# A change to a kernel

A Trainium2 kernel in raw Bass. Each change is traced through the code before it is run; then its result is given, and at the end why.

## The inputs

From the reference program:

~~~python
D_MODEL = 2048
BATCH = 1
SEQ = 256
DEPTH = 2
D_MIX = D_MODEL
GROUP = D_MIX // 4
MLA_HEADS = 4
MLA_NOPE = 128
MLA_ROPE = 64
MLA_V = GROUP // MLA_HEADS
MLA_QK = MLA_NOPE + MLA_ROPE
Q_LORA = 512
KV_LORA = 256
ROPE_BASE = 10000.0
ATT_BLOCK = 128
SC_WIDTH = GROUP
SC_K = 3
CF_WIDTH = GROUP
CF_K = 31
RET_HEADS = 4
RET_DV = GROUP // RET_HEADS
RET_DK = RET_DV // 2
RET_CHUNK = 128
D_FF = 5632
FFN_K = 3
PLE_DIM = 256
EPS = 1e-6
IN_SIZES = (Q_LORA, KV_LORA, MLA_ROPE,
            SC_WIDTH, SC_WIDTH, SC_WIDTH,
            CF_WIDTH, CF_WIDTH,
            RET_HEADS * RET_DK, RET_HEADS * RET_DK,
            RET_HEADS * RET_DV, RET_HEADS * RET_DV)
N_IN = sum(IN_SIZES)
F32 = jnp.float32
D_MIX_2 = D_MODEL
N_GROUPS = 4
GROUP_W = D_MIX_2 // N_GROUPS
HEAD_DIM = 128
N_HEADS = GROUP_W // HEAD_DIM
DIFF_QK_DIM = HEAD_DIM // 2
MOBA_BLOCK = 256
MOBA_TOPK = 3
MOBA_Q_CHUNK = 64
GLA_DK = HEAD_DIM // 2
GLA_DV = HEAD_DIM
GLA_RANK = 16
GLA_TAU = 16.0
Q_BLOCK = 128
def setup_inputs(seed=0):
    out = dict(first_inputs(seed))
    for name, value in second_inputs(seed + 1).items():
        if name != "x":
            out[name + "_2"] = value
    return out
def setup_inputs(seed=0):
    import zlib
    import numpy as np
    out = dict(_drawn_inputs(seed))
    spreads = {}
    factors = {'g_qa': 8.0,
     'g_kva': 8.0,
     'g_qn': 8.0,
     'g_kn': 8.0,
     'g_cf_ln': 5.729,
     'b_cf_ln': 6.252,
     'g_ret': 6.941,
     'g_ffn': 2.857,
     'g_pe': 8.0,
     'norm_g_2': 4.63,
     'fox_fb_2': 64.0,
     'diff_lam_2': 6.033,
     'diff_norm_g_2': 8.0,
     'gla_ba_2': 5.877,
     'gla_norm_g_2': 8.0,
     'final_norm_g_2': 7.635}
    for name, (base, spread) in spreads.items():
        noise = np.random.default_rng([zlib.crc32(name.encode()), seed]).standard_normal(out[name].shape)
        drawn = base * np.exp(spread * noise) if base else spread * noise
        out[name] = jnp.asarray(drawn.astype(out[name].dtype))
    for name, factor in factors.items():
        out[name] = (out[name] * factor).astype(out[name].dtype)
    return out
~~~

## The kernel

This version passes the check below. Parts that the changes do not touch are left out, as marked.

~~~python
from contextlib import ExitStack
import numpy as np
import concourse.bass as bass
from concourse import mybir
F32 = mybir.dt.float32
F32R = mybir.dt.float32r
I32 = mybir.dt.int32
ALU = mybir.AluOpType
ACT = mybir.ActivationFunctionType
AX = mybir.AxisListType.X
P = 128
T = 256
# ... lines 13 to 15 left out
L = 2
# ... lines 17 to 27 left out
LEVELS = (128, 64, 32, 16, 8, 4, 2, 1)
# ... lines 29 to 62 left out
    for half in FINE:
# ... lines 64 to 81 left out
CONST_AT, CONST_W = {}, 0
# ... lines 83 to 92 left out
def vector_places():
    at, places, n = {}, [], 0
# ... lines 95 to 101 left out
def packed_vectors(inputs):
    packed = np.zeros((P, VECTOR_COLUMNS), np.float32)
    for name, l, per, at in vector_places()[1]:
# ... lines 105 to 107 left out
        elif name in ("g_qn", "g_kn"):
            packed[:, at] = v[0:P]
            packed[:, at + 1] = np.tile(v[P:192], 2)
# ... lines 111 to 153 left out
VALUE_AT = {"gla": 4, "fox": 8, "diff": 8, "moba": 8, "ret": 4}
# ... lines 155 to 160 left out
    both = np.zeros((D, 64), np.float32)
# ... lines 162 to 174 left out
        self.first = first
# ... lines 176 to 181 left out
def _build(nc, d, out, ctx):
    def sb(name, shape, dt=F32):
        return ctx.enter_context(nc.sbuf_tensor(name, shape, dt))
# ... lines 185 to 193 left out
    ones = sb("ones", [P, P])
    eps = sb("eps", [P, 1])
# ... lines 196 to 212 left out
    inv_rms = sb("inv_rms", [P, 8])
# ... lines 214 to 217 left out
    w4 = sb("w4", [P, 4, T])
    small = sb("small", [P, T])
    small2 = sb("small2", [P, T])
# ... lines 221 to 230 left out
    ctx.enter_context(nc.sbuf_tensor("rest_of_y", [P, 48 * T - 2 * GC * 2 * T], F32))
    bank = [ctx.enter_context(nc.psum_tensor(f"bank{b}", [P, 512], F32)) for b in range(4)]
    pS = ctx.enter_context(nc.psum_tensor("pS", [P, 512], F32))
    pT = ctx.enter_context(nc.psum_tensor("pT", [P, 512], F32))
    pO = ctx.enter_context(nc.psum_tensor("pO", [P, 512], F32))
    pX = ctx.enter_context(nc.psum_tensor("pX", [P, 512], F32))
    aux = [pS, pT, pO, pX]
    sems = {}
    def S(name):
        if name not in sems:
            sems[name] = ctx.enter_context(nc.semaphore(name))
        return sems[name]
    def C(name, a=0, b=None):
        at, w = CONST_AT[name]
        return cst[:, at + a:at + (w if b is None else b)]
    col_at = vector_places()[0]
    def col(name, l, k=0):
        at = col_at[name, l] + k
        return cols[:, at:at + 1]
# ... lines 250 to 350 left out
    def _(pool):
        pool.memset(ones[:], 1.0).then_inc(S("pool_const"), 1)
        pool.memset(zeros[:], 0.0).then_inc(S("pool_const"), 1)
        pool.memset(eps[:], EPS).then_inc(S("pool_const"), 1)
# ... lines 355 to 358 left out
        def square_sum(final, chunks=DC):
# ... lines 360 to 365 left out
            for c in range(chunks):
# ... lines 367 to 372 left out
                if c:
                    pool.wait_ge(S("pool_sq"), done["sq"])
                    ins = pool.tensor_tensor(sqacc[:], sqacc[:], sqtmp[:], ALU.add)
                    if c < chunks - 1:
                        ins.then_inc(S("pool_add"), 1)
                        done["add"] += 1
                    else:
                        ins.then_inc(S("square_sum"), 1)
# ... lines 381 to 417 left out
        for l in range(L):
            for c in range(2):
                for i in range(4):
# ... lines 421 to 424 left out
                    for u in range(2):
                        decay = level_decays[n % 2][:, u, :]
                        pool.tensor_tensor(w4[:, 2 * u, :], z[:, 2 + c, :], decay, ALU.mult)
                        ins = pool.tensor_tensor(w4[:, 2 * u + 1, :], z[:, c, :], decay, ALU.mult)
                    ins.then_inc(S("level_ready"), 1)
# ... lines 430 to 439 left out
    def _(pe):
        cnt = {}
        def nth(name):
            cnt[name] = cnt.get(name, 0) + 1
            return cnt[name]
        def high_first(key, h_base, order, middle):
# ... lines 446 to 448 left out
            for u in range(2):
# ... lines 450 to 454 left out
                for k in chunks:
# ... lines 456 to 458 left out
                    pe.matmul(b[:, 0:T], whi[:, n % RAW, w], r.src[:, k, 0:T], start=k == chunks[0], stop=False,
                              skip_group_check=True)
                    pe.matmul(b[:, 0:T], wlo[:, n % RAW, w], r.src[:, k, 0:T], start=False, stop=k == chunks[-1],
                              skip_group_check=True)
# ... lines 463 to 472 left out
        def run(key, operand=None, beside=None, base=None, free=None, order=None, high=None, middle=None):
# ... lines 474 to 476 left out
            for i, j in groups(pe, r, 0):
# ... lines 478 to 493 left out
                for at in range(r.kt):
# ... lines 495 to 497 left out
                    if opening and at % 4 == 0:
                        pe.wait_ge(*((S("lo_ready"), 1) if at == 12 else (S("lo_part"), at // 4 + 1)))
# ... lines 500 to 519 left out
        def value_slab(r, g):
# ... lines 521 to 524 left out
            for kk in range(4):
                k, w = 4 * g + kk, slice(4 * P * kk, 4 * P * kk + 4 * P)
                if kk == 2:
                    at = by_first[r.first]
# ... lines 529 to 536 left out
        def norm_column(first):
            pe.wait_ge(S("evac"), first + 1)
            for t in range(2):
                last = pe.matmul(pX[:, t:t + 1], rms[:, t * P:(t + 1) * P], ones[:, 0:1], start=True, stop=True,
                                 skip_group_check=True)
            last.then_inc(S("column_sum"), 1)
        def both_units(l):
            r = by["pe", l]
            for u in range(2):
                n = r.first + u
                pe.wait_ge(S("lo_ready"), n + 1)
                for p in range(4):
# ... lines 549 to 551 left out
                    for o in range(2):
                        dst = b[:, o * T:(o + 1) * T]
                        for k in range(2):
                            w = slice(8 * P * k + P * (2 * p + o), 8 * P * k + P * (2 * p + o + 1))
                            pe.matmul(dst, whi[:, n % RAW, w], r.src[:, k, 0:T], start=k == 0, stop=False,
                                      skip_group_check=True)
                            pe.matmul(dst, whi[:, n % RAW, w], r.src[:, k, T:2 * T], start=False, stop=False,
                                      skip_group_check=True)
                            last = pe.matmul(dst, wlo[:, n % RAW, w], r.src[:, k, 0:T], start=False, stop=k == 1,
                                             skip_group_check=True)
                    last.then_inc(S("slab_done" if p == 3 else "pe_out"), 1)
        def norm_sum():
# ... lines 564 to 571 left out
            pe.matmul(pX[:, 0:T], ones[:], sqacc[:], start=True, stop=True).then_inc(S("norm_sum"), 1)
# ... lines 573 to 579 left out
        def pair_unit(key, banks, free):
# ... lines 581 to 584 left out
            for p in range(outs // 2):
                pe.wait_ge(*free[p])
                b = bank_of(r, banks[p])
                for o in range(2):
                    dst = b[:, o * T:(o + 1) * T]
                    for k in range(r.kt):
                        w = slice(r.m * k + P * (2 * p + o), r.m * k + P * (2 * p + o + 1))
                        pe.matmul(dst, whi[:, n % RAW, w], r.src[:, k, 0:T], start=k == 0, stop=False,
                                  skip_group_check=True)
                        pe.matmul(dst, whi[:, n % RAW, w], r.src[:, k, T:2 * T], start=False, stop=False,
                                  skip_group_check=True)
                        last = pe.matmul(dst, wlo[:, n % RAW, w], r.src[:, k, 0:T], start=False, stop=k == r.kt - 1,
                                         skip_group_check=True)
# ... lines 598 to 612 left out
        def key_sums(l):
            pe.wait_ge(S("key_sq"), l + 1)
            for t in range(2):
                tok = slice(t * P, (t + 1) * P)
                pe.matmul(pX[:, 4 * t:4 * t + 4], z[0:64, 6, tok], ones[0:64, 0:4], start=True, stop=False,
                          skip_group_check=True)
# ... lines 619 to 650 left out
        def ret_scores(l, h):
            half = slice(64 * (h % 2), 64 * (h % 2) + 64)
# ... lines 653 to 657 left out
            pe.matmul(pT[:, T:384], rk[:, P:T], rq[:, P:T], start=False, stop=True,
                      skip_group_check=True).then_inc(S("ret_scores"), 1)
# ... lines 660 to 668 left out
        def score_halves(q, kk):
            pe.wait_ge(S("masked"), cnt["scores"])
            cnt["scores"] += 2
            for a, b, q0, w in ((0, P, 0, P), (P, 3 * P, P, T)):
                for u, to in enumerate((pS, pX)):
                    half = slice(64 * u, 64 * u + 64)
# ... lines 675 to 683 left out
        def fox_scores(h, q, kk, l):
# ... lines 685 to 688 left out
            for a, b, q0, w in ((0, P, 0, P), (P, 3 * P, P, T)):
                pe.matmul(pS[:, a:b], q[:, q0:q0 + P], kk[:, 0:w], start=True, stop=False)
                last = pe.matmul(pS[:, a:b], fox_cum[:, q0:q0 + P], fox_keys[:, h, 0:w], start=False, stop=True)
            last.then_inc(S("scores"), 1)
        def turn_values(chunk, to):
            nth("values")
            for e in range(2):
                for b in range(2):
                    last = pe.transpose(to[:, (2 * e + b) * P:(2 * e + b + 1) * P], z[:, chunk + e, b * P:(b + 1) * P],
                                        C("ident"))
            last.then_inc(S("values_turned"), 1)
        def weighted(chunk, values):
# ... lines 701 to 703 left out
            if nth("weighted") > 1:
                pe.wait_ge(S("o_taken"), cnt["weighted"] - 1)
            pe.matmul(pO[:, 0:T], z[:, chunk, 0:P], probT[:, 0:T], start=True, stop=False)
            pe.matmul(pO[:, P:T], z[:, chunk, P:T], probT[:, T:384], start=False, stop=True).then_inc(S("head_pv"), 1)
        def decay_logits(l):
            pe.wait_ge(S("evac"), by["misc", l].first + 1)
            pe.wait_ge(S("tables_in"), 32)
            pe.wait_ge(S("norm_column"), L + l + 1)
            for c in range(2):
                last = pe.matmul(pX[:, c * T:(c + 1) * T], wa2[:, l, c * P:(c + 1) * P], small[0:16, :],
                                 start=c == 0, stop=True, skip_group_check=True)
            last.then_inc(S("decay_logits"), 1)
        def gla_levels(l, c, i):
            if i == 0:
# ... lines 718 to 721 left out
                for to in (pS, pT):
                    pe.matmul(to[:, 0:384], zeros[:, 0:P], zeros[:], start=True, stop=True, skip_group_check=True)
            pe.wait_ge(S("level_ready"), 8 * l + 4 * c + i + 1)
            for v in (2 * i, 2 * i + 1, 8)[0:3 if i == 3 else 2]:
                half = (LEVELS + (0,))[v]
                for e in range(2):
                    ke, qe = w4[64 * e:64 * e + 64, 2 * (v % 2), :], w4[64 * e:64 * e + 64, 2 * (v % 2) + 1, :]
                    if half == 0:
                        ke, qe = z[64 * e:64 * e + 64, 2 + c, :], z[64 * e:64 * e + 64, c, :]
                    coarse, fine = (pS, pT)[e], (pX, pO)[e]
                    if half >= 32:
                        for s in range(0, T, 2 * half):
                            kk, row = s // P, s % P
                            c0 = s + half if kk == 0 else T + s + half - P
                            last = pe.matmul(coarse[row:row + half, c0:c0 + half], ke[:, s:s + half],
                                             qe[:, s + half:s + 2 * half], start=False, stop=True,
                                             skip_group_check=True)
                    else:
                        f = FINE.index(half)
                        for s in range(0, T, 32):
                            kk, row = s // P, s % P
                            c0 = f * 64 + kk * 32
                            last = pe.matmul(fine[row:row + 32, c0:c0 + 32], ke[:, s:s + 32], qe[:, s:s + 32],
                                             start=True, stop=True, skip_group_check=True)
            last.then_inc(S("level_done"), 1)
        def gla_weighted(l, c):
            pe.wait_ge(S("gla_soft"), 2 * (2 * l + c + 1))
            pe.wait_ge(S("gla_mid"), 2 * l + c + 1)
            for e in range(2):
                v, p = z[:, 4 + 2 * c + e, :], soft[:, e, :]
                left, right = ((pS, pT), (pX, pO))[e]
                pe.matmul(left[:, 384:512], v[:, 0:P], p[:, 0:P], start=True, stop=True, skip_group_check=True)
                pe.matmul(right[:, 384:512], v[:, 0:P], p[:, P:T], start=True, stop=False, skip_group_check=True)
                last = pe.matmul(right[:, 384:512], v[:, P:T], p[:, T:384], start=False, stop=True,
                                 skip_group_check=True)
            last.then_inc(S("gla_pv"), 1)
# ... lines 758 to 774 stand in the diff
                if l == 0:
                    pe.wait_ge(S("const_in"), 16)
                lora_sums(l, 0)
            if s == 19:
                pe.wait_ge(S("values"), 2 * l + 2)
                pe.wait_ge(S("evac"), by["kv", l].first + 3)
                turn_halves(vtok[:, P:T], [z[:, 4, :], z[:, 5, :]], pS)
# ... lines 782 to 786 left out
        def behind_first(l, s):
# ... lines 788 to 794 left out
            if s == 9:
                spread([(pX[:, c * P:(c + 1) * P], c) for c in range(4)])
            if s == 13:
                pe.wait_ge(S("turn_gains"), l + 1)
                pe.wait_ge(S("evac"), by["zkr", l].first + 1)
                turn_halves(vtok[:, 0:P], [small[:]], pO)
            if s == 16:
                key_sums(l)
                pe.wait_ge(S("unit_taken"), 4 * l + 3)
                turn_values(12, pS)
                pe.wait_ge(S("evac"), kv + 1)
                turn_values(14, pT)
            if s == 18:
                spread([((pX, pX, pO, pO)[h][:, (h % 2) * T + t * P:(h % 2) * T + (t + 1) * P], 4 * t + h)
# ... lines 809 to 811 left out
            if 20 <= s < 24:
                h = s - 20
                half = slice(64 * (h % 2), 64 * (h % 2) + 64)
                pe.wait_ge(S("query_turned"), l + 1)
                scores([(z[:, h, :], z[:, 8 + h, :]), (z[half, 4 + h // 2, :], z[half, 6 + h // 2, :])],
                       (S("keys_scaled"), l + 1))
            if s in (23, 24):
# ... lines 819 to 821 left out
                if s == 24:
                    pe.wait_ge(S("rope_done"), 2 * l + 1)
                turn_halves(C("rot_mla"), [z[:, first, :], z[:, first + 1, :]], pX)
            if 27 <= s < 31:
# ... lines 826 to 835 stand in the diff
            if s == 39:
                spread([(pX[:, c * P:(c + 1) * P], c) for c in range(2)])
        def within_slab(l, s):
            if s == 24:
# ... lines 840 to 848 left out
        def after_slab(l, s):
# ... lines 850 to 852 left out
                decay_logits(l)
            if 13 <= s < 17:
                gla_levels(l, 0, s - 13)
            if 18 <= s < 22:
# ... lines 857 to 864 stand in the diff
                fox_scores(s - 24, z[:, 8 + s - 24, :], z[:, 12 + s - 24, :], l)
            if s in (33, 35, 37, 39):
                weighted(28 + (s - 33) // 2, (S("evac"), by["moba", l].first))
            if s in (30, 32, 34, 36):
                h = (s - 30) // 2
                pe.wait_ge(S("rope_pair"), 8 * l + (2 if h < 2 else 4))
# ... lines 871 to 878 stand in the diff
                h = s - 45
                scores([(z[:, h, :], z[:, 4 + h, :])], (S("rope_pair"), 8 * l + 8))
        pe.wait_ge(S("pool_const"), 4)
        hbase = 0
        for l in range(L):
# ... lines 884 to 911 left out
        for l in range(L):
# ... lines 913 to 919 left out
        for t in range(2):
            pe.matmul((pS, pT)[t][:, 0:1], sqacc[:, t * P:(t + 1) * P], ones[:, 0:1], start=True, stop=False,
                      skip_group_check=True)
        pe.wait_ge(S("last_square"), 1)
        for t in range(2):
            last = pe.matmul((pS, pT)[t][:, 0:1], w4[:, 0, t * P:(t + 1) * P], ones[:, 0:1], start=False, stop=True,
                             skip_group_check=True)
        last.then_inc(S("last_sums"), 1)
        pe.wait_ge(S("last_inverse"), 1)
        for t in range(2):
            last = pe.matmul(pX[:, t * P:(t + 1) * P], inv_rms[:, t:t + 1].to_broadcast([P, P]), C("ident"),
                             start=True, stop=True, skip_group_check=True)
        last.then_inc(S("last_spread"), 1)
    @block.scalar
    def _(act):
        cnt, tapping = {}, []
        def nth(name):
            cnt[name] = cnt.get(name, 0) + 1
            return cnt[name]
        def link(ins):
            k = nth("link")
            ins.then_inc(S("act_order"), 1)
# ... lines 942 to 980 left out
        def take_column():
            act.wait_ge(S("column_sum"), nth("column"))
            act.activation(inv_col[:], pX[:, 0:2], ACT.Copy, scale=1.0 / P).then_inc(S("norm_column"), 1)
        def value_out(r):
# ... lines 985 to 988 left out
            act.wait_ge(S("norm_column"), cnt["column"])
            for t in range(2):
                heads = bank_of(r, n0 + t)[:].rearrange("p (h e) -> p h e", h=4)
                last = act.activation(z[:, chunk:chunk + 4, t * P:(t + 1) * P], heads, ACT.Copy,
                                      scale=inv_col[:, t:t + 1])
            last.then_inc(S("evac"), 4)
        def root(dst, src, mean):
            act.activation(dst, src, ACT.Sqrt, scale=mean, bias=eps[:]).then_inc(S("root"), 1)
        def norm():
            act.wait_ge(S("norm_sum"), nth("norm"))
            act.activation(rms[:], pX[:, 0:T], ACT.Sqrt, scale=1.0 / D, bias=eps[:]).then_inc(S("rms"), 1)
# ... lines 1000 to 1004 left out
        def x_hi(g, l, name, base, lo=0, hi=DC, handed=None):
            for c in range(lo, hi):
# ... lines 1007 to 1011 left out
                act.activation(H[:, c, 0:T], x[:, c, :], ACT.Copy, scale=col(g, l, c)).then_inc(S("h_hi"), 1)
        def exp_rows(unit):
            k = nth("exp")
            act.wait_ge(S("row_max"), k)
            for b, (lo, hi) in enumerate(((0, P), (P, 384))):
                last = act.activation(soft[:, unit, lo:hi], soft[:, unit, lo:hi], ACT.Exp,
                                      bias=stat[:, 4 * unit + b:4 * unit + b + 1],
                                      accum_out=stat[:, 4 * unit + 2 + b:4 * unit + 3 + b])
            last.then_inc(S("exp"), 1)
        def take_values(chunk, frm):
            act.wait_ge(S("values_turned"), nth("values"))
            act.activation(z[:, chunk:chunk + 2, :].rearrange("p a t -> p (a t)"), frm[:], ACT.Copy).then_inc(S("values"), 1)
        def take_head_probs():
            act.wait_ge(S("probs_turned"), nth("take"))
            act.wait_ge(S("head_pv"), nth("v") - 1)
            act.activation(probT[:], pT[:, 0:384], ACT.Copy).then_inc(S("probT"), 1)
        def take_o(dst):
            act.wait_ge(S("head_pv"), cnt["v"])
            act.activation(dst, pO[:, 0:T], ACT.Copy).then_inc(S("o_taken"), 1)
# ... lines 1031 to 1033 left out
        def beside_first(l, s):
# ... lines 1035 to 1038 left out
            if s == 5:
                squares(w4[:], z[:, 0:4, :], "lora_part", (S("evac"), by["zq", l].first + 6))
                squares(z[:, 12:14, :], z[:, 4:6, :], "lora_sq", (S("lora_part"), l + 1))
            if s == 8:
                act.wait_ge(S("lora_sums"), l + 1)
                for g, width in ((0, 512), (2, 256)):
                    last = act.activation(inv_rms[:, g:g + 2], pX[:, g:g + 2], ACT.Sqrt, scale=1.0 / width, bias=eps[:])
                last.then_inc(S("root"), 1)
# ... lines 1047 to 1056 left out
            if s == 15:
                act.wait_ge(S("unit_taken"), 4 * l + 2)
                squares(w4[:], z[:, 8:12, :], "key_sq", (S("rope_key_sq"), l + 1))
            if s == 16:
                take_values(12, pS)
                take_values(14, pT)
                act.wait_ge(S("key_sums"), l + 1)
                act.activation(inv_rms[:], pX[:, 0:8], ACT.Sqrt, scale=1.0 / 192, bias=eps[:]).then_inc(S("root"), 1)
                act.wait_ge(S("unit_taken"), 4 * l + 4)
                squares(w4[:], z[:, 0:4, :], "query_sq", (S("evac"), by["qn", l].first + 1))
            if s == 17:
                squares(rstd[:], z[:, 4:6, :].rearrange("p a t -> p (a t)"), "query_sq", (S("evac"), by["qr", l].first + 1))
            if s == 19:
                act.wait_ge(S("query_sums"), l + 1)
                act.activation(inv_q[:], pT[:, 0:8], ACT.Sqrt, bias=eps_q[:]).then_inc(S("query_root"), 1)
# ... lines 1072 to 1076 left out
                exp_rows((s - 20) % 2)
            if 29 <= s < 33:
                nth("v")
                take_o(y[:, 12 + s - 29, :])
# ... lines 1081 to 1087 stand in the diff
                act.wait_ge(S("cf_sums"), l + 1)
                act.activation(inv_rms[:, 0:2], pX[:, 0:2], ACT.Sqrt, scale=1.0 / 512, bias=eps[:]).then_inc(S("root"), 1)
            if s == 40:
                for c in range(4):
                    act.wait_ge(S("cf_scaled"), 4 * l + c + 1)
                    act.activation(y[:, 8 + c, :], z[:, 24 + c, :], ACT.Silu,
                                   bias=col("b_cf_ln", l, c)).then_inc(S("cf_y"), 1)
# ... lines 1095 to 1126 left out
        def tap_products(l):
            for c in POOL_CF:
                u, o = z[:, 28 + c, :], z[:, 24 + c, :]
                act.wait_ge(S("evac"), by["cfa", l].first + c + 1)
                act.activation(o, u, ACT.Identity, scale=col("w_cf", l, 30 * 4 + c),
                               bias=col("b_cf", l, c)).then_inc(S("cf_bias"), 1)
                yield
                for s in range(1, 31):
# ... lines 1135 to 1137 left out
                    act.activation(product[:, n % TAP_RING, s:T], u[:, 0:T - s], ACT.Copy,
                                   scale=col("w_cf", l, (30 - s) * 4 + c)).then_inc(S("cf_product"), 1)
# ... lines 1140 to 1154 left out
        def log_sigmoids(l):
# ... lines 1156 to 1158 left out
            link(act.activation(w4[:, 0:2, :], tmp[:, 0:2, :], ACT.Abs))
            act.activation(fox_ln, fox_ln, ACT.Exp, scale=-1.0)
            link(act.activation(w4[:, 0:2, :], w4[:, 0:2, :], ACT.Exp, scale=-1.0))
            act.activation(fox_ln, fox_ln, ACT.Ln, bias=1.0).then_inc(S("fox_ln"), 1)
            act.activation(w4[:, 0:2, :], w4[:, 0:2, :], ACT.Ln, bias=1.0).then_inc(S("decay_ln"), 1)
        def level_exps(n):
# ... lines 1165 to 1167 left out
            act.activation(level, level, ACT.Exp, scale=-1.0).then_inc(S("level_exp"), 1)
        def gla_mid(pair):
# ... lines 1170 to 1172 left out
            for e in range(2):
                last = act.activation(soft[:, e, P:T], (pS, pT)[e][:, P:T], ACT.Copy, scale=0.125)
            last.then_inc(S("gla_mid"), 1)
        def gla_take(l, c):
            act.wait_ge(S("gla_pv"), 2 * l + c + 1)
            for e in range(2):
                left, right = ((pS, pT), (pX, pO))[e]
                act.activation(y[:, 12 + 2 * c + e, 0:P], left[:, 384:512], ACT.Copy)
                last = act.activation(y[:, 12 + 2 * c + e, P:T], right[:, 384:512], ACT.Copy)
            last.then_inc(S("gla_o"), 1)
# ... lines 1183 to 1191 stand in the diff
                           ACT.Silu).then_inc(S("silu"), 1)
        def beside_slab(l, s):
            if s == 9:
                log_sigmoids(l)
# ... lines 1196 to 1199 left out
            if s in (17, 22):
                gla_take(l, (s - 17) // 5)
            if 16 <= s < 20:
                level_exps(8 * l + 4 + s - 16)
# ... lines 1204 to 1210 stand in the diff
                take_o(y[:, 4 + (s - 33) // 2, :])
            if 47 <= s < 51:
                take_o(y[:, 8 + s - 47, :])
            if 25 <= s < 29 or s in (32, 34, 36, 38) or 46 <= s < 50:
# ... lines 1215 to 1237 left out
        def scaled_outputs(lo, hi):
            if lo == 0:
                act.activation(inv_q[:, 0:1], eps[:], ACT.Sqrt)
            for c in range(lo, hi):
                act.wait_ge(S("evac"), by["wout", L - 1].first + c + 1)
                if c == DC - 1:
                    act.activation(w4[:, 0, :], x[:, c, :], ACT.Square).then_inc(S("last_square"), 1)
                act.activation(z[:, c, :], x[:, c, :], ACT.Copy,
                               scale=col("final_norm_g_2", 0, c)).then_inc(S("scaled_x"), 1)
# ... lines 1247 to 1267 left out
        act.activation(pT_hl[:, :, :, 0:T], z[:, 16:20, :].rearrange("p (l c) t -> p l c t", l=L),
# ... lines 1269 to 1272 left out
        for l in range(L):
# ... lines 1274 to 1313 left out
        act.wait_ge(S("probT"), 8 * L)
        at = CONST_AT["decay0"][0]
        act.dma_start(cst[:, at:at + 4 * T], d["tables"]).then_inc(S("tables_in"), 16)
# ... lines 1317 to 1334 left out
    def _(dve):
        cnt = {}
        def nth(name):
            cnt[name] = cnt.get(name, 0) + 1
            return cnt[name]
        def link(ins, name="dve_order"):
            k = nth(name)
            ins.then_inc(S(name), 1)
# ... lines 1343 to 1384 left out
        def rooted(n=T, o=0):
            dve.wait_ge(S("root"), nth("root"))
            link(dve.reciprocal(rstd[:, o:o + n], rstd[:, o:o + n]))
        def inverse():
            dve.wait_ge(S("rms"), nth("rms"))
            link(dve.reciprocal(rms[:], rms[:]))
        def invert(columns):
            dve.wait_ge(S("root"), nth("root"))
            dve.reciprocal(inv_rms[:, 0:columns], inv_rms[:, 0:columns]).then_inc(S("inverted"), 1)
# ... lines 1394 to 1401 left out
        def y_lo(block_, lo, hi):
            for k in range(lo, hi):
                c = Y_ORDER[block_][k]
                dve.wait_ge(S("h_hi"), DC * cnt["h"] + k + 1)
                dve.tensor_tensor(H[:, c, T:2 * T], y[:, c, :], H[:, c, 0:T].bitcast(F32),
                                  ALU.subtract).then_inc(S("h_ready"), 1)
        def residual(key, last=None):
# ... lines 1409 to 1413 left out
        def link_in_loop(ins, i, j, per=1, at=0):
            k = cnt.get("looplink", 0) + (4 * i + j) * per + at + 1
            ins.then_inc(S("dve_loop_order"), 1)
# ... lines 1417 to 1419 left out
        def mask_max(unit, scale, frm=pS):
# ... lines 1421 to 1444 left out
        def rope_two(pair, cos, sin, px):
            dve.wait_ge(S("rotated"), nth("rot"))
            turned = tmp[:, 0:2, :]
            cos, sin = (a.rearrange("p (a t) -> p a t", a=1).to_broadcast([P, 2, T]) for a in (cos, sin))
# ... lines 1449 to 1451 left out
        def mask_rows(unit, h):
            dve.wait_ge(S("scores"), nth("mask"))
            for t, (lo, hi) in enumerate(((0, P), (P, 384))):
                ins = dve.scalar_tensor_tensor(soft[:, unit, lo:hi], pS[:, lo:hi], inv_q[:, 4 * t + h:4 * t + h + 1],
                                               C("causal", lo, hi), ALU.mult, ALU.add)
            link(ins, "masked")
# ... lines 1458 to 1460 left out
        def cf_taps(l):
            for c in DVE_CF:
                u, o = z[:, 28 + c, :], z[:, 24 + c, :]
                link(dve.tensor_scalar(o, u, col("w_cf", l, 30 * 4 + c), col("b_cf", l, c), ALU.mult, ALU.add),
                     "cf_taps")
                yield
                for s in range(1, 31):
                    link(dve.scalar_tensor_tensor(o[:, s:T], u[:, 0:T - s], col("w_cf", l, (30 - s) * 4 + c),
                                                  o[:, s:T], ALU.mult, ALU.add), "cf_taps")
                    yield
        def lora_scaled(l):
            dve.wait_ge(S("spread"), nth("spread"))
            for c in range(6):
                ins = dve.scalar_tensor_tensor(z[:, c, :], z[:, c, :], col("g_qa", l, c) if c < 4 else col("g_kva", l, c - 4),
                                               pX[:, 0:T] if c < 4 else pX[:, T:2 * T], ALU.mult, ALU.mult)
            ins.then_inc(S("lora_f32"), 1)
# ... lines 1477 to 1480 left out
        def turn_gains(l):
            dve.tensor_tensor(g_qk[:, l:l + 1], col("g_qn", l), col("g_kn", l), ALU.mult).then_inc(S("g_qk"), 1)
            dve.tensor_scalar(vtok[:, 0:P], C("rot_mla"), col("g_kn", l, 1), None, ALU.mult)
            dve.tensor_scalar(vtok[:, P:T], C("rot_mla"), col("g_qn", l, 1), None, ALU.mult).then_inc(S("turn_gains"), 1)
        def key_rope(l):
            dve.wait_ge(S("rotated"), nth("rot"))
            dve.wait_ge(S("trig"), 1)
            dve.scalar_tensor_tensor(small2[:], small[:], col("g_kn", l, 1), trig[:, 0, :], ALU.mult, ALU.mult)
            link(dve.tensor_tensor(tmp[:, 1, :], pO[:, 0:T], trig[:, 1, :], ALU.mult))
            link(dve.tensor_tensor(small2[:], small2[:], tmp[:, 1, :], ALU.add), "key_rope")
        def keys_scaled(l):
            dve.wait_ge(S("spread"), nth("spread"))
            dve.wait_ge(S("g_qk"), l + 1)
            for p, px in enumerate((pX, pO)):
# ... lines 1495 to 1497 left out
                for e in range(2):
                    half = slice(64 * e, 64 * e + 64)
                    ins = dve.tensor_tensor(z[half, 6 + p, :], small2[half, :], px[half, e * T:(e + 1) * T], ALU.mult)
            ins.then_inc(S("keys_scaled"), 1)
        def query_turned(l):
# ... lines 1503 to 1505 left out
            cos, sin = (trig[:, a, :].rearrange("p (a t) -> p a t", a=1).to_broadcast([P, 2, T]) for a in range(2))
            link(dve.tensor_tensor(turned, pS[:].rearrange("p (a t) -> p a t", a=2), sin, ALU.mult))
            link(dve.scalar_tensor_tensor(pair, pair, col("g_qn", l, 1), cos, ALU.mult, ALU.mult))
            dve.tensor_tensor(pair, pair, turned, ALU.add).then_inc(S("query_turned"), 1)
        def decayed(l, h):
            dve.wait_ge(S("ret_scores"), HEADS * l + h + 1)
            dve.wait_ge(S("head_pv"), 8 * l + 4 + h)
# ... lines 1513 to 1524 stand in the diff
                mask_rows((s - 20) % 2, s - 20)
            if 27 <= s < 31:
                decayed(l, s - 27)
            if s == 40:
# ... lines 1529 to 1535 left out
        def after_first(l, s):
# ... lines 1537 to 1556 left out
            if s == 19:
                query_turned(l)
                dve.wait_ge(S("query_root"), l + 1)
                link(dve.reciprocal(inv_q[:], inv_q[:]))
            if 20 <= s < 24:
                probs(None, (s - 20) % 2)
            if s in (23, 24):
# ... lines 1564 to 1570 stand in the diff
                dve.wait_ge(S("cf_sum"), l + 1)
                for c in range(4):
                    o = z[:, 24 + c, :]
                    dve.scalar_tensor_tensor(o, pX[:, 0:T], -1.0 / 512, o, ALU.mult, ALU.add).then_inc(S("cf_centred"), 1)
            if s == 38:
                invert(2)
            if s == 39:
                dve.wait_ge(S("spread"), nth("spread"))
                for c in range(4):
                    o = z[:, 24 + c, :]
                    dve.scalar_tensor_tensor(o, o, col("g_cf_ln", l, c), pX[:, 0:T],
# ... lines 1582 to 1584 left out
        def decay_inputs(l):
            dve.wait_ge(S("decay_logits"), l + 1)
            for c in range(2):
                dve.tensor_scalar(tmp[:, c, :], pX[:, c * T:(c + 1) * T], col("gla_ba_2", l, c), None,
                                  ALU.add).then_inc(S("decay_x"), 1)
            dve.tensor_scalar(fox_f, small[fox_at, :], col("fox_fb_2", l)[fox_at], None,
                              ALU.add).then_inc(S("fox_x"), 1)
        def decay_logs(l):
# ... lines 1593 to 1595 left out
            for c in range(2):
                link(dve.scalar_tensor_tensor(tmp[:, c, :], tmp[:, c, :], 0.0, w4[:, c, :], ALU.min, ALU.subtract))
                link(dve.tensor_scalar(tmp[:, c, :], tmp[:, c, :], 1.0 / 16, None, ALU.mult))
        def fox_sums(l):
# ... lines 1600 to 1603 left out
            rows = C("fox_rows")[fox_at, :]
# ... lines 1605 to 1610 left out
        def decay_sums(l, c):
            if 8 * l + 4 * c:
                dve.wait_ge(S("level_diff"), 8 * l + 4 * c)
            link(dve.memset((small2, small)[1 - c][:], 1.0))
            link(dve.tensor_tensor_scan((small2, small)[c][:], (small2, small)[1 - c][:], tmp[:, c, :], 0.0,
                                        ALU.mult, ALU.add))
        def level_diffs(c, i, n):
            if n > 1:
                dve.wait_ge(S("level_ready"), n - 1)
            for u in range(2):
                half = LEVELS[2 * i + u]
                cum = (small2, small)[c][:].rearrange("p (n w) -> p n w", w=2 * half)
                ref = cum[:, :, half - 1:half].to_broadcast([P, T // (2 * half), 2 * half])
                ins = dve.tensor_tensor(level_decays[n % 2][:, u, :].rearrange("p (n w) -> p n w", w=2 * half), cum, ref, ALU.subtract)
            ins.then_inc(S("level_diff"), 1)
        def gla_softened(pair, e):
# ... lines 1627 to 1629 left out
            link(dve.tensor_tensor(probT[:], (pX, pO)[e][:, 0:384], C("fine"), ALU.mult))
            link(dve.tensor_reduce(vtok[:, 0:64], probT[:].rearrange("p (f q) -> p q f", f=6), AX, ALU.add))
            sums = vtok[:, 0:64].rearrange("p (k a t) -> p k a t", k=2, a=1).to_broadcast([P, 2, 4, 32])
            where = C("block32").rearrange("p (a j t) -> p a j t", a=1, j=4).to_broadcast([P, 2, 4, 32])
            diag = tmp[:, pair % 2, :]
            link(dve.tensor_tensor(diag.rearrange("p (k j t) -> p k j t", k=2, j=4), sums, where, ALU.mult))
            dve.wait_ge(S("gla_mid"), pair + 1)
            for k in range(2):
                at = slice(T * k, T * k + P)
# ... lines 1639 to 1653 stand in the diff
                dve.wait_ge(S("tables_in"), 32)
            pair, turned = z[:, chunk:chunk + 2, :], tmp[:, 0:2, :]
            both = sin.rearrange("p (a t) -> p a t", a=1).to_broadcast([P, 2, T])
            link(dve.stream_shuffle(turned, pair, swap))
            link(dve.tensor_tensor(turned, turned, both, ALU.mult))
            dve.wait_ge(S("rope_cos"), cnt["rope_cos"])
            link(dve.tensor_tensor(pair, decays, turned, ALU.add), "rope_pair")
        def gated(l, first, gate, count, scale=1.0):
            dve.wait_ge(S("silu"), nth("silu"))
            for c in range(count):
                dve.scalar_tensor_tensor(y[:, first + c, :], y[:, first + c, :], scale, z[:, gate + c, :],
                                         ALU.mult, ALU.mult).then_inc(S("y_gated"), 1)
        def before_split(l, s):
# ... lines 1667 to 1681 left out
            if 30 <= s < 38:
                dve.wait_ge(S("probs_turned"), turns + 4 + max((s - 31) // 2, 0))
                dve.wait_ge(S("probs"), turns + 4 + (s - 30) // 2)
                mask_max(s % 2, 64 ** -0.5, (pS, pX)[s % 2])
# ... lines 1686 to 1692 left out
        def after_split(l, s):
            if 12 <= s < 15:
                level_diffs(0, s - 11, 8 * l + s - 11)
            if 16 <= s < 20:
                level_diffs(1, s - 16, 8 * l + 4 + s - 16)
            if s in (16, 21):
# ... lines 1699 to 1718 stand in the diff
                gated(l, 12, 12, 4)
            if s == 53:
                gated(l, 0, 16, 4)
            if s == 57:
# ... lines 1723 to 1725 left out
        def setup():
# ... lines 1727 to 1729 left out
            inv = C("inv_freq")
# ... lines 1731 to 1749 left out
            for l in range(L):
# ... lines 1751 to 1754 left out
        def setup_end():
            dve.wait_ge(S("lam_exp"), 1)
            for l in range(L):
# ... lines 1758 to 1782 left out
        inverse()
        for l in range(L):
# ... lines 1785 to 1802 left out
            for key, base, at, chunk in (("kv", 15, n + 3, 14), ("qn", 16, n + 1, 2), ("qr", 17, n + 2, 4)):
                for _ in run((key, l), None, base):
                    dve.tensor_copy(z[:, chunk:chunk + 2, :].rearrange("p a t -> p (a t)"),
                                    bank_of(by[key, l], at)[:]).then_inc(S("evac"), 1)
# ... lines 1807 to 1886 left out
        dve.reciprocal(inv_rms[:, 0:2], inv_rms[:, 0:2]).then_inc(S("last_inverse"), 1)
# ... lines 1888 to 1893 left out
def kernel(**inputs):
# ... lines 1895 to 1900 left out
    for key, name, l, kt, m, count, cols, k0 in slab_table():
        if key[0] in VALUE_AT:
            at = VALUE_AT[key[0]]
# ... lines 1904 to 1916 left out
~~~

## The check

Each version is built for the chip and then run in the instruction-level simulator with its race detector on. The run must end, and the outputs must be finite and agree with the reference within bounds. A version can fail by a data race, a semaphore race, a deadlock, NaN or inf, wrong values, a read of memory that it has not written, or a refusal by the build. The simulator fills memory that was never written with NaN and refuses most reads of bytes that still belong to an earlier tile.

## Change 1, to the kernel above

~~~diff
--- before.py
+++ after.py
@@ -758,17 +758,14 @@
         def o_sums():
             pe.wait_ge(S("o_sq"), nth("o_sums"))
             for h in range(HEADS):
-                for t in range(2):
-                    last = pe.matmul(pX[:, 2 * h + t:2 * h + t + 1], w4[:, h, t * P:(t + 1) * P], ones[:, 0:1],
-                                     start=True, stop=True, skip_group_check=True)
+                last = pe.matmul(pX[32 * h:32 * h + 32, 0:T], ones[:, 0:32], w4[:, h, :], start=True, stop=True,
+                                 skip_group_check=True)
             last.then_inc(S("o_sums"), 1)
-        def o_spread(half):
+        def o_spread(inverse, at):
             pe.wait_ge(S("o_inv"), cnt["o_sums"])
-            if nth("o_spread") > 1:
-                pe.wait_ge(S("o_normed"), cnt["o_spread"] - 1)
-            for c in range(4):
-                last = pe.matmul(pX[:, c * P:(c + 1) * P], inv_rms[:, 4 * half + c:4 * half + c + 1].to_broadcast([P, P]),
-                                 C("ident"), start=True, stop=True, skip_group_check=True)
+            for h, to in enumerate((pX, pS, pT, pO)):
+                last = pe.matmul(to[:, at:at + T], ones[32 * h:32 * h + 1, :], inverse[32 * h:32 * h + 1, :],
+                                 start=True, stop=True, skip_group_check=True)
             last.then_inc(S("o_spread"), 1)
         def within_first(l, s):
             if s == 7:
@@ -826,10 +823,10 @@
                 ret_scores(l, s - 27)
             if s == 33:
                 o_sums()
-            if s in (34, 35):
-                o_spread(s - 34)
+            if s == 34:
+                o_spread(w4[:, 0, :], 0)
             if s == 36:
-                pe.wait_ge(S("o_normed"), 2 * l + 2)
+                pe.wait_ge(S("o_normed"), 4 * l + 4)
                 channel_sums(l)
             if s == 38:
                 channel_squares(l)
@@ -857,8 +854,6 @@
                 gla_levels(l, 1, s - 18)
             if s == 23:
                 pe.wait_ge(S("gla_o"), 2 * l + 2)
-            if s in (25, 26):
-                o_spread(s - 25)
             if 25 <= s < 29:
                 turn_probs((s - 25) % 2)
             if 24 <= s < 28:
@@ -871,8 +866,11 @@
                 score_halves(z[:, 20 + h, :], z[:, 24 + h, :])
             if s == 41:
                 o_sums()
-            if s in (42, 43):
-                o_spread(s - 42)
+            if s == 42:
+                o_spread(w4[:, 0, :], 0)
+                o_spread(small2[:], T)
+            if s == 45:
+                pe.wait_ge(S("o_normed"), 4 * L + 8 * (l + 1))
             if 46 <= s < 50:
                 turn_probs((s - 46) % 2)
             if 45 <= s < 49:
@@ -1081,7 +1079,7 @@
             if s == 32:
                 o_squares(12, (S("o_taken"), 8 * (l + 1)))
             if s == 33:
-                o_root()
+                o_root(w4[:, 0, :])
             if s == 37:
                 squares(z[:, 16:20, :], z[:, 24:28, :], "cf_sq", (S("cf_centred"), 4 * (l + 1)))
             if s == 38:
@@ -1183,9 +1181,9 @@
         def o_squares(first, wait):
             act.wait_ge(*wait)
             act.activation(w4[:], y[:, first:first + 4, :], ACT.Square).then_inc(S("o_sq"), 1)
-        def o_root():
+        def o_root(to):
             act.wait_ge(S("o_sums"), nth("o_root"))
-            act.activation(inv_rms[:], pX[:, 0:8], ACT.Sqrt, scale=1.0 / P, bias=eps[:]).then_inc(S("o_root"), 1)
+            act.activation(to, pX[:, 0:T], ACT.Sqrt, scale=1.0 / P, bias=eps[:]).then_inc(S("o_root"), 1)
         def silu(l, first, count, done):
             act.wait_ge(S("evac"), by["gates", l].first + done)
             act.activation(z[:, first:first + count, :], z[:, first:first + count, :],
@@ -1204,7 +1202,7 @@
             if s == 23:
                 o_squares(12, (S("gla_o"), 2 * l + 2))
             if s in (24, 41):
-                o_root()
+                o_root(small2[:] if s == 24 else w4[:, 0, :])
             if 26 <= s < 30:
                 take_o(y[:, s - 26, :])
             if s in (33, 35, 37, 39):
@@ -1513,12 +1511,11 @@
             dve.tensor_tensor(probT[:, 0:T], pT[:, 0:T], C(f"decay{h}"), ALU.mult)
             dve.tensor_tensor(probT[:, T:384], pT[:, T:384], C(f"decay{h}", 0, P), ALU.mult).then_inc(S("probT"), 1)
         def ret_normed(l, first):
-            dve.wait_ge(S("o_spread"), nth("o_spread"))
-            for e in range(2):
-                h = first + e
-                ins = dve.scalar_tensor_tensor(y[:, 12 + h, :], y[:, 12 + h, :], col("g_ret", l, h),
-                                               pX[:, e * T:(e + 1) * T], ALU.mult, ALU.mult)
-            ins.then_inc(S("o_normed"), 1)
+            if first == 0:
+                dve.wait_ge(S("o_spread"), nth("o_spread"))
+            for h in (first, first + 1):
+                dve.scalar_tensor_tensor(y[:, 12 + h, :], y[:, 12 + h, :], col("g_ret", l, h), (pX, pS, pT, pO)[h][:, 0:T],
+                                         ALU.mult, ALU.mult).then_inc(S("o_normed"), 1)
         def before_first(l, s):
             if 20 <= s < 24:
                 dve.wait_ge(S("probs_turned"), 4 * l + max(s - 21, 0))
@@ -1564,7 +1561,7 @@
                 first = 16 + 2 * (s - 23)
                 rope_two(z[:, first:first + 2, :], trig[:, 2, :], trig[:, 3, :], pX)
             if s == 33:
-                o_inverse()
+                o_inverse(w4[:, 0, :])
             if s in (34, 35):
                 ret_normed(l, 2 * (s - 34))
             if s == 36:
@@ -1639,15 +1636,14 @@
                 ins = dve.scalar_tensor_tensor(soft[:, e, at], (pS, pT)[e][:, at], 0.125, diag[:, k * P:(k + 1) * P],
                                                ALU.mult, ALU.add)
             link(ins, "gla_soft")
-        def o_inverse():
+        def o_inverse(root):
             dve.wait_ge(S("o_root"), nth("o_root"))
-            dve.reciprocal(inv_rms[:], inv_rms[:]).then_inc(S("o_inv"), 1)
-        def o_normed(first, gain):
+            dve.reciprocal(root, root).then_inc(S("o_inv"), 1)
+        def o_normed(first, gain, at):
             dve.wait_ge(S("o_spread"), nth("o_spread"))
-            for e in range(2):
-                ins = dve.scalar_tensor_tensor(y[:, first + e, :], y[:, first + e, :], gain, pX[:, e * T:(e + 1) * T],
-                                               ALU.mult, ALU.mult)
-            ins.then_inc(S("o_normed"), 1)
+            for h, frm in enumerate((pX, pS, pT, pO)):
+                dve.scalar_tensor_tensor(y[:, first + h, :], y[:, first + h, :], gain, frm[:, at:at + T], ALU.mult,
+                                         ALU.mult).then_inc(S("o_normed"), 1)
         def rope_pair(key, chunk, swap, sin):
             dve.wait_ge(S("evac"), by[key].first + chunk - CHUNK[key[0]] + 2)
             if nth("rope_cos") == 1:
@@ -1699,20 +1695,20 @@
                 gla_softened(2 * l + (s - 16) // 5, 1)
             if s == 22:
                 fox_sums(l)
-            if s in (24, 41):
-                o_inverse()
+            if s in (32, 41):
+                o_inverse(small2[:] if s == 32 else w4[:, 0, :])
             if 24 <= s < 28:
                 probs(None, s % 2)
-            if s in (25, 26):
-                o_normed(12 + 2 * (s - 25), col("gla_norm_g_2", l))
             if 27 <= s < 31:
                 rope_pair(("diff", l), DIFF_ROPES[s - 27], SWAP_8, C("sin_diff"))
             if s in (31, 33, 35, 37):
                 probs(neglam[:, l:l + 1])
             if s in (38, 39, 40, 44):
                 rope_pair(("moba", l), MOBA_ROPES[min(s, 41) - 38], SWAP_16, C("sin_moba"))
-            if s in (42, 43):
-                o_normed(4 + 2 * (s - 42), col("diff_norm_g_2", l))
+            if s == 42:
+                o_normed(4, col("diff_norm_g_2", l), 0)
+            if s == 43:
+                o_normed(12, col("gla_norm_g_2", l), T)
             if 45 <= s < 49:
                 probs(None, (s - 45) % 2)
             if s == 51:
~~~

### Trace

1. The hunks in order.
 - PE `o_sums`: four M=32 matmuls into `pX[32h:32h+32, 0:T]` replace eight one-column ones.
 - PE `o_spread`: four K=1 matmuls into pX, pS, pT, pO at columns `at:at+T`; its wait on `o_normed` goes.
 - PE first phase: one spread at s=34; the s=36 wait becomes `4 * l + 4`.
 - PE slab phase: the spreads at 25 and 26 go; s=42 makes two spreads (w4 at 0, small2 at T); s=45 waits for `4 * L + 8 * (l + 1)`.
 - ACT `o_root(to)`: writes w4[:, 0, :] or small2, `[128, 256]`.
 - DVE `ret_normed`: one wait, four increments per layer, reads four banks.
 - DVE `o_inverse(root)` in place; `o_normed` covers four heads at column `at`.
 - DVE schedule: GLA inverse at s=32; `o_normed` at s=42 (columns 0) and s=43 (columns T).

2. `o_sums` shapes. `ones[:, 0:32]` is K=128, M=32; `w4[:, h, :]` is K=128, N=256. The output begins at partition 0, 32, 64 or 96, and takes 1 KiB of a 2 KiB bank. Head h's sum of squares is repeated on the 32 rows of quadrant h, so all 128 rows of `pX[:, 0:T]` are written before `o_root` reads them. The Trainium skill's PSUM page limits the `first_mm` clearing to the bank and the written quadrants, so the four groups do not disturb each other.

3. `o_spread` operands. `ones[32 * h:32 * h + 1, :]` and `inverse[32 * h:32 * h + 1, :]` start on the same partition, 96 at most. The Trainium skill's TensorE page names 0/32/64/96 as row positions. The product is 1.0 times the inverse of head h, on all 128 rows, which is the value wanted. Could concurrent row tiles meet in one bank? Inside one spread, h=0..3 go to pX, pS, pT, pO, one bank each. In the second spread each bank gets the same row tile again. No two row tiles share a bank within these calls.

4. First-phase chain, l=0. `o_squares` waits `o_taken` 8 and increments `o_sq`; PE waits `o_sq` and increments `o_sums`; ACT waits it, so PE has finished reading w4 before ACT overwrites `w4[:, 0, :]`. DVE waits `o_root`, inverts and increments `o_inv`; PE waits `o_inv` before the spread. Are pS, pT and pO free? All eight heads' outputs were taken, and these depend on the scores and masks, so the earlier reads of those banks are behind this chain. `ret_normed(l, 0)` waits once at s=34, and s=35 reads pT and pO under the same increment, which follows the fourth matmul. This part closes.

5. Counts of `o_normed`. The first phase gives four per layer, so `4 * l + 4` is 4 then 8. The slab phase gives eight per layer after 4L=8: 16, then 24, matching `4 * L + 8 * (l + 1)`. The two separate `for l in range(L)` loops in the PE body agree with that. `o_spread` on DVE: one wait per layer in the first phase and two in the slab phase, against one and two increments. No count is off.

6. GLA root kept in small2. ACT writes it at s=24, after `o_sums`, `o_sq`, `gla_o`, `gla_pv` and hence `gla_soft` of the last pair. The printed scans and `level_diffs` that touch small2 come before that on the DVE. `fox_sums` is partly left out, so its buffers cannot be checked. DVE inverts at s=32 and PE reads at s=42 after `o_inv` reaches the count of all `o_sums` calls. The next printed writer, DVE in a later layer, comes after the DVE has waited the second `o_spread` increment. This closes on the printed lines.

7. The removed spreads at s=25 and 26 carried a PE wait on `o_inv`, which also kept PE from overwriting pX before ACT's root had read it. Who replaces it? The next printed pX write is `score_halves` at s=30. Before it, `turn_probs` runs at 25..28 for the fox rows; those probabilities come from ACT `exp_rows`, which is issued after `o_root` at s=24. ACT is strict FIFO. The wait inside `turn_probs` is left out, but the value path ACT, DVE, PE needs it; nothing printed points to a fault here.

8. The two spreads at s=42. PE issues, with no wait on DVE between:
 `o_spread(w4[:, 0, :], 0)`: writes columns 0:256 of pX, pS, pT, pO, then `o_spread` += 1.
 `o_spread(small2[:], T)`: its only wait is `o_inv` >= `cnt["o_sums"]`, the same value already met; it writes columns 256:512 of the same four banks, then += 1.
 With two first-phase increments and l=0, the counter goes 2, 3, 4.

9. DVE at s=42 runs `o_normed(4, ..., 0)`, whose wait is for the third increment. It then reads `pX[:, 0:T]`, then pS, pT, pO at 0:T. Does anything hold the second spread back until those reads end? The old line `pe.wait_ge(S("o_normed"), cnt["o_spread"] - 1)` is gone, and the new `o_normed` wait stands at s=45. Does anything hold the DVE until the second spread is done? Only `o_normed(12, ..., T)` at s=43 waits for the fourth increment, after the first four reads are issued. So PE's write to `pX[:, 256:512]` and DVE's read of `pX[:, 0:256]` are unordered, and likewise in pS, pT and pO.

10. Are disjoint columns enough? The bytes differ, but each tensor is `[P, 512]` fp32, exactly one bank, and both accesses cover all four quadrants. The Trainium skill's PSUM page states that a TensorE write and a VectorE read in one bank and quadrant collide even at disjoint columns, and that software must order them by bank. The third increment is released just as the second set of matmuls goes out, so overlap is likely as well as permitted. The same happens at l=1.

11. Remaining places. `o_normed(12, ..., T)` reads under the last increment, with PE held at s=45 before its next printed scores. The four-bank read at 0:T in the first phase has no second spread beside it. Gating of `y[12:16]` is after s=43 on the DVE, so the later normalisation still precedes it.

12. Weighing. Arithmetic, counts and the chains through `o_inv` hold on the printed lines. The fault met first is at s=42 of the first slab layer: PE's second spread and DVE's first normalisation share four PSUM banks with no order in either direction. A lesser doubt is whether the builder takes an operand starting at partition 96. The forecast is a PSUM bank conflict reported as a data race.

Verdict before the run: it fails with a data race (chance of passing: 13 in 100).

### Result

The version failed with a data race.

~~~text
PsumBankConflict: PSUM bank conflict (core 0): DVE READ(pX) and the earlier PE WRITE(pX) both use PSUM bank 7, partitions 0-31, and nothing orders them: the earlier instruction is PE instruction #15553 and engine DVE is only synchronized with PE instructions through #15552.
Prior Instruction I-14435 :  PE Matmult wait:S[o_inv]>=4 out=[dt.float32@pX_set+256:[[512, 128], [1, 256]]] in=[dt.float32@small2_set:[[256, 1], [1, 256]], dt.float32@ones_set:[[128, 1], [1, 128]]] start_tensor_calc=True stop_tensor_calc=True tile_size=(32, 128) tile_position=(0, 0) 
Current Instruction I-28456 : DVE TensorScalarPtr wait:S[o_spread]>=3 out=[dt.float32@y_set+1024:[[4096, 128], [1, 256]]] in=[dt.float32@y_set+1024:[[4096, 128], [1, 256]], dt.float32@cols_set+982:[[1006, 128], [1, 1]], dt.float32@pX_set:[[512, 128], [1, 256]]] op0=AluOpType.mult reverse0=False op1=AluOpType.mult reverse1=False apply_transpose=False is_tensor_scalar_addr=False is_scalar_tensor_tensor=True is_tensor_tensor_scan=False negate_second_output=False  update:S[o_normed]++1
~~~

## Trying a fix

Steps 8 to 10 found it: DVE's `o_spread` >= 3 covers PE through #15552; #15553, the second spread's write at pX+256, shares bank 7 with DVE's read. Both spreads must finish before the first read. An added DVE wait for `L + 2 * (l + 1)` supplies that and keeps them together.

~~~diff
--- before.py
+++ after.py
@@ -1707,4 +1707,5 @@
                 rope_pair(("moba", l), MOBA_ROPES[min(s, 41) - 38], SWAP_16, C("sin_moba"))
             if s == 42:
+                dve.wait_ge(S("o_spread"), L + 2 * (l + 1))
                 o_normed(4, col("diff_norm_g_2", l), 0)
             if s == 43:
~~~

The added waits are for 4 and 6, the totals after both spreads of each slab layer, so all eight matmuls precede the eight DVE reads. PE's second spread needs nothing later from DVE, so no cycle arises; the `o_normed` wait at s=45 guards the next printed writes. The main risk is a left-out PE write at s=43 or 44, or a conflict hidden until now in small2 or in the newly used pS, pT and pO. Chance of passing: 82 in 100.

The patched version passed the check.

The run confirms that the ordering closes the reported conflict and passes the check; it was not run on a chip. The patch cures the fault. It gives up overlap of DVE's first reads with PE's second spread. "Both spreads must finish before the first read" is too strong: a PE wait on `o_normed` before the second spread would order them the other way. No left-out PE write at s=43 or 44 failed the check.

## Why change 1 failed

The deciding rule comes from the message and from the Trainium skill's PSUM page: a TensorE write and a VectorE read in one bank and quadrant collide even at disjoint columns, raising `PSUM_COLLISION` with mostly wrong data read. A chip that overlaps the two is harmed. In the passing kernel each spread after the first waited for `o_normed`, and DVE waited for each spread.

The trace in hindsight. Steps 8 to 10 decided it and hold. Step 7 rested on the left-out wait of `turn_probs`, and step 6 on the left-out part of `fox_sums`. The doubt in step 12 about operands at partition 96 is settled for the builder and simulator by the patched version, which keeps them; on a chip it is not run. That version also leaves out the spreads at 25 and 26, with their waits, that step 7 discusses, and passes.

To carry over. When two producer calls are put back to back into different columns of the same PSUM banks, check that every later write into a bank is ordered against the consumer's read of it: either the consumer's wait covers that write too, not just the write of the columns it reads, or the producer waits for the read before it writes.
